# A change to a kernel

A Trainium2 kernel in raw Bass. Each change is traced through the code before it is run; then its result is given, and at the end why.

## The inputs

From the reference program:

~~~python
D_MODEL = 1024
BATCH = 1
SEQ = 512
DEPTH = 2
GRID_W = 64
GLA_HEADS = 4
GLA_DK = 64
GLA_DV = 128
GLA_RANK = 16
GLA_TAU = 16.0
GLA_CHUNK = 64
NA_HEADS = 8
NA_DH = 64
WIN_H = 8
WIN_W = 16
Q_BLOCK_W = 16
K_BLOCK_W = 32
N_EXPERTS = 32
N_GROUPS = 4
EXPERTS_PER_GROUP = N_EXPERTS // N_GROUPS
TOP_K = 2
D_EXPERT = 512
MOE_BLOCK = 128
GLA_QK_W = GLA_HEADS * GLA_DK
GLA_V_W = GLA_HEADS * GLA_DV
NA_W = NA_HEADS * NA_DH
MIX_W = GLA_V_W + NA_W
IN_W = 2 * GLA_QK_W + 2 * GLA_V_W + 2 * GLA_RANK + 3 * NA_W
EPS = 1e-6
NEG = -1e30
kernel_name = "hybrid_gla_natten_grouped_moe_encoder"
_drawn_inputs = setup_inputs
def setup_inputs(seed: int = 0) -> dict:
    key = jax.random.key(seed)
    ks = jax.random.split(key, 20)
    nrm = lambda k, s: jax.random.normal(k, s, jnp.float32)
    D = D_MODEL
    return {
        "x": nrm(ks[0], (BATCH, SEQ, D)),
        "c": nrm(ks[1], (BATCH, D)),
        "w_ada": nrm(ks[2], (DEPTH, D, 6 * D)) * (0.5 * D ** -0.5),
        "b_ada": nrm(ks[3], (DEPTH, 6 * D)) * 0.02,
        "attn_norm": 1.0 + 0.05 * nrm(ks[4], (DEPTH, D)),
        "ffn_norm": 1.0 + 0.05 * nrm(ks[5], (DEPTH, D)),
        "w_in": nrm(ks[6], (DEPTH, D, IN_W)) * D ** -0.5,
        "gla_gate_w": nrm(ks[7], (DEPTH, 2, GLA_RANK, GLA_QK_W)) * GLA_RANK ** -0.5,
        "gla_gate_b": 0.1 * nrm(ks[8], (DEPTH, 2, GLA_QK_W)),
        "gla_out_norm": 1.0 + 0.05 * nrm(ks[9], (DEPTH, GLA_DV)),
        "na_q_norm": 1.0 + 0.05 * nrm(ks[10], (DEPTH, NA_DH)),
        "na_k_norm": 1.0 + 0.05 * nrm(ks[11], (DEPTH, NA_DH)),
        "na_rpb": 0.02 * nrm(ks[12], (DEPTH, NA_HEADS, 2 * WIN_H - 1, 2 * WIN_W - 1)),
        "w_out": nrm(ks[13], (DEPTH, MIX_W, D)) * MIX_W ** -0.5,
        "router_w": nrm(ks[14], (D, N_EXPERTS)) * D ** -0.5,
        "router_b": 0.01 * nrm(ks[15], (N_EXPERTS,)),
        "w1": nrm(ks[16], (DEPTH, N_EXPERTS, D, D_EXPERT)) * D ** -0.5,
        "w3": nrm(ks[17], (DEPTH, N_EXPERTS, D, D_EXPERT)) * D ** -0.5,
        "w2": nrm(ks[18], (DEPTH, N_EXPERTS, D_EXPERT, D)) * D_EXPERT ** -0.5,
    }
def setup_inputs(seed=0):
    import zlib
    import numpy as np
    out = dict(_drawn_inputs(seed))
    spreads = {}
    factors = {'na_q_norm': 8.0, 'na_k_norm': 4.388, 'na_rpb': 8.0}
    for name, (base, spread) in spreads.items():
        noise = np.random.default_rng([zlib.crc32(name.encode()), seed]).standard_normal(out[name].shape)
        drawn = base * np.exp(spread * noise) if base else spread * noise
        out[name] = __import__('jax').numpy.asarray(drawn.astype(out[name].dtype))
    for name, factor in factors.items():
        out[name] = (out[name] * factor).astype(out[name].dtype)
    return out
~~~

## The kernel

This version passes the check below. Parts that the changes do not touch are left out, as marked.

~~~python
from contextlib import ExitStack
import concourse.bass as bass
from concourse import mybir
F32 = mybir.dt.float32
I32 = mybir.dt.int32
ALU = mybir.AluOpType
ACT = mybir.ActivationFunctionType
AX = mybir.AxisListType.X
P = 128
T = 512
D = 1024
L = 2
KD = D // P
TT = T // P
ROWS, COLS = 8, 64
# ... lines 16 to 28 left out
KEY_AT = [0, 1, 3, 4]
# ... lines 30 to 43 left out
    def at(self, l, n):
        assert self.first + n > 0
        return l * self.per + self.first + n
def tile_plan():
# ... lines 48 to 60 left out
    fill = [[("kn", 0)], [("kn", 1)], [("kn", 2)], [("kn", 3)], [("ada", 4), ("vf", 0)],
            [("vf", 1), ("vt", 0, 0), ("vt", 0, 1)],
            [("vf", 2), ("vt", 1, 0), ("vt", 1, 1), ("vf", 3), ("vt", 2, 0), ("vt", 2, 1), ("vt", 3, 0), ("vt", 3, 1)]]
    who = {"kn": "d", "ada": "d", "kms": "a", "vf": "a", "vt": "a"}
# ... lines 65 to 67 left out
            t += [(("kms", n - 1), "a")] if c == 1 and 1 <= n <= 4 else []
        t += [(k, who[k[0]]) for k in fill[n]]
    for pre in ("qn", "o"):
        ms = pre[0] + "ms"
# ... lines 72 to 82 stand in the diff
    t += [(("log_T",), "a"), (("logits",), "d"), (("rank",), "d"), (("over",), "d"), (("slot",), "d")]
    return t
def build(nc, A):
    plan = tile_plan()
    index = {key: n for n, (key, _) in enumerate(plan)}
    taken, seen = {}, {"a": 0, "d": 0}
    mean_of = {"kn": "kms", "qn": "qms", "o": "oms"}
    order = sorted(plan, key=lambda e: index[(mean_of[e[0][0]], e[0][1])] + 0.5 if e[0][0] in mean_of else index[e[0]])
    for key, who in order:
        seen[who] += 1
        taken[key] = (who, seen[who])
    with ExitStack() as ctx:
        def sb(name, shape, dt=F32):
            return ctx.enter_context(nc.sbuf_tensor(name, shape, dt))
        def sig(name, per, first=0):
            return Signal(nc, ctx, name, per, first)
        ring = sb("ring", [P, 6, 4096])
        x_sb = sb("x_sb", [P, TT, D])
        hT = sb("hT", [P, KD, T])
        pool_a = sb("pool_a", [P, 6656])
# ... lines 103 to 108 left out
        ident = sb("ident", [P, P])
# ... lines 110 to 113 left out
        after = sb("after", [P, P])
        before = sb("before", [P, P])
# ... lines 116 to 131 left out
        rsm = sb("rsm", [P, 2, 4])
# ... lines 133 to 145 left out
        qscale = sb("qscale", [P, 1])
        lo = sb("lo", [P, 4])
        tok8 = sb("tok8", [P, 8])
        flat = ring[:, :, :].rearrange("p s n -> p (s n)")
        win_w = [flat[:, i * 2048:(i + 1) * 2048].rearrange("p (k n) -> p k n", k=KD) for i in range(2)]
        ada_w = [v[:, a:a + 2048].rearrange("p (k n) -> p k n", k=KD)
                 for v, a in ((flat, 4096), (flat, 6144), (pool_b, 0), (pool_b, 2048))]
        bias_row = [brow[:, 0, :], brow[:, 1, :], pool_b[:, 4608:4864], pool_b[:, 4864:5120]]
        Z = 8192
        def z(n):
            nonlocal Z
            Z += n
# ... lines 158 to 164 stand in the diff
        bT = z(2048).rearrange("p (r n) -> p r n", r=2)
        khat = z(2048).rearrange("p (c n) -> p c n", c=TT)
        q_lev = [q_both[:, 0:1024], khat[:, 0:2, :].rearrange("p c n -> p (c n)")]
        k_lev = [k_lev0, ek2]
        sg_exp = khat
        gtab = flat[:, Z - 2048 - 8 * 265:Z - 2048].rearrange("p (h m) -> p h m", h=8)
# ... lines 171 to 173 left out
        assert Z == 6 * 4096
        cat = hT
        qT = pool_a[:, 0:1024]
        kT = pool_a[:, 1024:2048]
# ... lines 178 to 184 stand in the diff
        hgT = pool_a[:, 2048:3072].rearrange("p (u k s) -> p u k s", u=2, k=KD)
        sil = pool_a[:, 3072:4096].rearrange("p (u n) -> p u n", u=2)
        gTs = pool_a[:, 4096:4608].rearrange("p (u n) -> p u n", u=2)
        y_sb = pool_a[:, 4608:5632].rearrange("p (u n) -> p u n", u=2)
        kn = pool_b[:, 0:2048].rearrange("p (d t) -> p d t", d=4)
        vn = pool_b[:, 2048:5632].rearrange("p (n f) -> p n f", n=7)
        sq = pool_c[:, 0:1024].rearrange("p (u n) -> p u n", u=2)
        rt = pool_c[:, 1024:2048].rearrange("p (u n) -> p u n", u=2)
        lfx = pool_c[0:33, 0:512]
        xn = [[pool_c[:, a * D:(a + 1) * D] for a in (0, 1, 0, 1)],
              [pool_a[:, 2 * D:3 * D], pool_a[:, 3 * D:4 * D], pool_c[:, D:2 * D], pool_c[:, 0:D]]]
        yg = [v.rearrange("p (j n) -> p j n", j=2)
              for v in (hT[:, 0:4, :].rearrange("p k t -> p (k t)"), hT[:, 4:8, :].rearrange("p k t -> p (k t)"),
                        pool_a[:, 2048:4096], pool_a[:, 4096:6144])]
# ... lines 199 to 219 left out
        bank = [ctx.enter_context(nc.psum_tensor(f"bank{i}", [P, 512], F32)) for i in range(8)]
        rpb_pad = nc.dram_tensor("rpb_padded", [L, 8 * RPB_W + 2 * RPB_PAD], F32).ap()
        xn_dram = nc.dram_tensor("xn_rows", [T, D], F32).ap()
        y_dram = nc.dram_tensor("y_rows", [2 * T, D], F32).ap()
        tile_ready = sig("tile_ready", len(plan))
        act_took = sig("act_took", seen["a"])
        dve_took = sig("dve_took", seen["d"])
# ... lines 227 to 238 left out
        ada_in = [sig(f"ada_in{i}", 32 * (8 if i < 2 else 4), 32 * 2) for i in range(4)]
        bias_zero = sig("bias_zero", 1)
        ada_used = sig("ada_used", ADA_PIECES, 8)
        wo_in = [sig(f"wo_in{i}", 32) for i in range(2)]
# ... lines 243 to 249 stand in the diff
        la_done = sig("la_done", 4)
        dec_done = sig("dec_done", 1)
        ekx_done, khat_done = sig("ekx_done", 4), sig("khat_done", 4)
        st_done = sig("st_done", 1)
# ... lines 254 to 260 left out
        prob_done = sig("prob_done", 8)
        on_done = sig("on_done", 4)
        cat_n = sig("cat_n", 4)
# ... lines 264 to 279 left out
        def ready(eng, l, key):
            eng.wait_ge(tile_ready.s, tile_ready.at(l, index[key] + 1))
# ... lines 282 to 286 left out
        def pass_on(eng):
            eng.sem_inc(passed[id(eng)].s, 1)
        def amat_of(n):
            m, half = n // 2, n % 2
# ... lines 291 to 293 left out
        def free_bank(pe, l, key):
            n = index[key]
            if n >= RING:
                who, count = taken[plan[n - RING][0]]
                took = act_took if who == "a" else dve_took
                pe.wait_ge(took.s, took.at(l, count))
            return bank[n % RING]
# ... lines 301 to 304 left out
        def ap_of(v, off, dims):
            return bass.AP(tensor=v.tensor, offset=v.offset + off, ap=[v.ap[0]] + dims)
        def rep(v, n):
            return bass.AP(tensor=v.tensor, offset=v.offset, ap=list(v.ap) + [[0, n]])
# ... lines 309 to 323 left out
        def _(sp):
# ... lines 325 to 343 left out
            with sp.Fori(0, L) as l:
                def win_piece(m):
                    if m >= 2:
                        sp.wait_ge(tile_ready.s, tile_ready.at(l, index[last_of_piece[m - 2]] + 1))
# ... lines 348 to 376 left out
                sp.wait_ge(tile_ready.s, tile_ready.at(l, index[("qn", 3)] + 1))
# ... lines 378 to 426 left out
        def _(pe):
            def mm(out, lhsT, rhs, start, stop):
                return nc.tensor.matmul(out, lhsT, rhs, start=start, stop=stop, skip_group_check=True)
# ... lines 430 to 441 left out
            with pe.Fori(0, L) as l:
# ... lines 443 to 466 left out
                def ada_tile(n):
                    out = free_bank(pe, l, ("ada", n))
                    pe.wait_ge(ada_used.s, ada_used.at(l, 4 * (n + 1)))
                    if n in (0, 3):
                        mm(out[:, :], ones[:, :], acc[:, 0:512], True, True).then_inc(tile_ready.s, 1)
                        out = free_bank(pe, l, ("ada", n, 1))
                        mm(out[:, :], ones[:, :], acc[:, 512:1024], True, True).then_inc(tile_ready.s, 1)
                    else:
                        sum_chunk(out, n).then_inc(tile_ready.s, 1)
# ... lines 476 to 490 left out
                last.then_inc(tile_ready.s, 1)
# ... lines 492 to 497 left out
                pe.wait_ge(act_took.s, act_took.at(l, taken[("lf",)][1]))
                pe.wait_ge(gatew_in.s, gatew_in.at(l, 48))
                for c in range(TT):
                    out = free_bank(pe, l, ("z", c))
                    mm(out[:, :], lfx[:, c * P:(c + 1) * P], gatew[:, :], True, True).then_inc(tile_ready.s, 1)
# ... lines 503 to 506 left out
                for r in range(2):
                    for d in range(2):
# ... lines 509 to 512 left out
                        last.then_inc(tile_ready.s, 1)
                for c in range(2, 4):
                    token_tile(("v", 1, c), w, lambda k: hT[:, k, c * P:(c + 1) * P])
                for c in range(TT):
                    out = free_bank(pe, l, ("kx", c))
                    mm(out[:, 0:256], after[:, :], la[:, c, 0:256], True, True)
                    mm(out[:, 256:512], before[:, :], la[:, c, 256:512], True, True).then_inc(tile_ready.s, 1)
# ... lines 520 to 523 left out
                    last.then_inc(tile_ready.s, 1)
# ... lines 525 to 528 left out
                for s in range(TT - 1):
# ... lines 530 to 535 left out
                    last.then_inc(tile_ready.s, 1)
                def mean_tile(key, n, weights):
                    out = free_bank(pe, l, key)
                    pe.wait_ge(sq_done.s, sq_done.at(l, n + 1))
                    mm(out[:, :], weights[:, :], sq[:, n % 2, :], True, True).then_inc(tile_ready.s, 1)
                def level_tiles(lev, kv, qv, mean_of=None):
                    for m in range(2):
                        outs = [free_bank(pe, l, ("P", lev, 2 * m + half)) for half in range(2)]
                        for n in range(4):
                            at = (n % 2) * T + (2 * m + n // 2) * P
                            for half in range(2):
                                rows = slice(64 * half, 64 * half + 64)
                                last = mm(outs[half][:, n * P:(n + 1) * P], kv[rows, at:at + P], qv[rows, at:at + P],
                                          True, True)
                                if n == 3:
                                    last.then_inc(tile_ready.s, 1)
# ... lines 552 to 557 left out
                for n, lev in enumerate(LEVELS):
# ... lines 559 to 562 left out
                    while done < len(plan) and plan[done][0][0] in FILLERS:
# ... lines 564 to 570 left out
                        else:
                            out = free_bank(pe, l, key)
                            pe.wait_ge(act_took.s, act_took.at(l, taken[("vf", key[1])][1]))
                            for n7 in range(4 * key[2], min(4 * key[2] + 4, 7)):
                                last = nc.tensor.transpose(out[:, (n7 % 4) * P:(n7 % 4 + 1) * P],
                                                           ekx[:, key[1] % 2, n7 * 64:n7 * 64 + P], ident[:, :])
                            last.then_inc(tile_ready.s, 1)
                        done += 1
                for i, ms in ((0, None), (1, 0), (2, 1), (3, 2), (None, 3)):
                    if i is not None:
                        feature_tile(("qn", i), piece(10 + i // 2), (i % 2) * P)
# ... lines 582 to 584 left out
                pe.wait_ge(dve_took.s, dve_took.at(l, taken[("P", 0, TT - 1)][1]))
                pe.wait_ge(st_done.s, st_done.at(l, 1))
                for i, ms in ((0, None), (1, 0), (2, 1), (3, 2), (None, 3)):
                    if i is not None:
                        out = free_bank(pe, l, ("o", i))
                        for c in range(TT):
                            o = out[:, c * P:(c + 1) * P]
                            mm(o, v_tm[:, c, i * P:(i + 1) * P], amat[:, c, i, :], True, False)
                            last = mm(o, st[:, c, i * P:(i + 1) * P], qd[:, i, c * P:(c + 1) * P], False, True)
# ... lines 594 to 613 stand in the diff
                            for cb in (2 * i, 2 * i + 1):
# ... lines 615 to 636 stand in the diff
                    pe.wait_ge(wo_in[m % 2].s, wo_in[m % 2].at(l, 16 * (m // 2 + 1)))
                    for kind, tt in LAST_Y if m == 3 else [("y", t) for t in range(TT)]:
                        if kind == "y":
                            token_tile(("y", m, tt), ada_w[m % 2], lambda k: cat[:, k, tt * P:(tt + 1) * P])
# ... lines 641 to 643 left out
                out = free_bank(pe, l, ("log_T",))
                for k in range(KD):
                    for tt in range(TT):
                        last = mm(out[tt * NE:(tt + 1) * NE, 0:P], rw_sb[:, k, :], hT[:, k, tt * P:(tt + 1) * P],
                                  k == 0, k == KD - 1)
                last.then_inc(tile_ready.s, 1)
                out = free_bank(pe, l, ("logits",))
                pe.wait_ge(act_took.s, act_took.at(l, taken[("log_T",)][1]))
                nc.tensor.transpose(out[:, 0:P], log_T, ident[:, :]).then_inc(tile_ready.s, 1)
                out = free_bank(pe, l, ("rank",))
# ... lines 654 to 664 left out
                last.then_inc(tile_ready.s, 1)
# ... lines 666 to 669 left out
                mm(out[:, NE:NE + 1], nov, ones[0:NE, 0:1], True, True).then_inc(tile_ready.s, 1)
# ... lines 671 to 674 left out
                last.then_inc(tile_ready.s, 1)
# ... lines 676 to 736 left out
        def _(act):
# ... lines 738 to 742 left out
            F = nc.scalar.activation
# ... lines 744 to 748 left out
            F(ctmp[:, :], c_sb[:, :], ACT.Exp, scale=-1.0).then_inc(c_act.s, 1)
            for l0 in range(L):
# ... lines 751 to 755 left out
                for half in range(2):
                    rows = slice(64 * half, 64 * half + 64)
# ... lines 758 to 770 left out
            with act.Fori(0, L) as l:
# ... lines 772 to 812 left out
                for d in range(2):
# ... lines 814 to 818 left out
                    F(qT[:, d * T:(d + 1) * T], b[:, :], ACT.Copy, scale=0.125).then_inc(act_took.s, 1)
                for d in range(2):
                    b = tile(("k", d))
                    F(kT[:, d * T:(d + 1) * T], b[:, :], ACT.Copy).then_inc(act_took.s, 1)
                b = tile(("lf",))
                act.wait_ge(dve_took.s, dve_took.at(l, taken[("ada", 0)][1]))
                F(lfx[0:32, :], b[0:32, :], ACT.Copy).then_inc(act_took.s, 1)
                def take_v(m, c0, c1):
                    for c in range(c0, c1):
                        b = tile(("v", m, c))
                        F(v_tm[:, c, m * 256:(m + 1) * 256], b[:, 0:256], ACT.Copy).then_inc(act_took.s, 1)
                def take_gate(h):
                    b = tile(("g", h))
                    F(sg[:, h, :], b[:, :], ACT.Copy).then_inc(act_took.s, 1)
                take_v(0, 0, TT)
                for c in range(TT):
# ... lines 835 to 840 left out
                    F(t1, t1, ACT.Ln, bias=one_c[:, 0:1]).then_inc(ln_done.s, 1)
                take_v(1, 0, 2)
                for r in range(2):
                    for d in range(2):
                        b = tile(("b", r, d))
                        F(bT[:, r, d * T:(d + 1) * T], b[:, :], ACT.Copy).then_inc(act_took.s, 1)
                act.wait_ge(act_took.s, act_took.at(l, taken[("b", 1, 1)][1]))
                take_v(1, 2, TT)
                for c in range(TT):
# ... lines 850 to 852 left out
                    F(ekx[:, c % 2, :], b[:, :], ACT.Exp, scale=TAU_INV).then_inc(act_took.s, 1)
                for r in range(2):
                    to = slice(64 * r, 64 * r + 64)
                    for half in range(2):
                        rows = slice(64 * half, 64 * half + 64)
# ... lines 858 to 863 left out
                def level_exp(n):
                    act.wait_ge(diff_q.s, diff_q.at(l, n + 1))
                    F(eq, eq, ACT.Exp, scale=TAU_INV).then_inc(exp_q.s, 1)
                    act.wait_ge(diff_k.s, diff_k.at(l, n + 1))
                    F(k_lev[n % 2], k_lev[n % 2], ACT.Exp, scale=TAU_INV).then_inc(exp_k.s, 1)
                take_gate(0), take_gate(1)
                level_exp(0)
                for c in range(TT):
                    b = tile(("P", 7, c))
                    F(amat_of(c), b[:, :].rearrange("p (c d i) -> p c d i", c=2, d=2), ACT.Copy
                      ).then_inc(act_took.s, 1)
                take_gate(2), take_gate(3)
                def squares(key, n):
                    b = tile(key)
                    if n >= 2:
                        ms = {"kn": "kms", "qn": "qms", "o": "oms"}
                        prev = [(a, i) for a in ("kn", "qn", "o") for i in range(4)][n - 2]
                        act.wait_ge(tile_ready.s, tile_ready.at(l, index[(ms[prev[0]], prev[1])] + 1))
                    F(sq[:, n % 2, :], b[:, :], ACT.Square).then_inc(sq_done.s, 1)
                def scales(key, n):
                    b = tile(key)
                    if n >= 2:
                        prev = [(a, i) for a in ("kn", "qn", "o") for i in range(4)][n - 2]
                        act.wait_ge(dve_took.s, dve_took.at(l, taken[prev][1]))
                    F(rt[:, n % 2, :], b[:, :], ACT.Ln, bias=eps_c[:, 0:1],
                      scale=1.0 if n < 8 else 1.0 / 128).then_inc(act_took.s, 1)
                    act.wait_ge(act_took.s, act_took.at(l, taken[key][1]))
                    F(rt[:, n % 2, :], rt[:, n % 2, :], ACT.Exp, scale=-0.5).then_inc(rt_done.s, 1)
                level_exp(1)
                for n, lev in enumerate(LEVELS):
                    if n < 5:
                        level_exp(n + 2)
                    if n == 6:
                        act.wait_ge(tile_ready.s, tile_ready.at(l, index[("P", LEVELS[5], TT - 1)] + 1))
                        F(sg_exp, sg[:, :, :], ACT.Exp, scale=-1.0).then_inc(gexp_done.s, 1)
                    at = index[("P", lev, TT - 1)] + 1
                    while plan[at][0][0] in FILLERS:
# ... lines 901 to 904 left out
                        elif key[0] != "ada":
                            b = tile(key)
                            f = key[1]
                            if key[0] == "vf":
                                if f >= 2:
                                    act.wait_ge(tile_ready.s, tile_ready.at(l, index[("vt", f - 2, 1)] + 1))
                                F(ekx[:, f % 2, :].rearrange("p (c r) -> p r c", r=ROWS),
                                  b[:, :].rearrange("p (r c) -> p r c", c=COLS), ACT.Copy).then_inc(act_took.s, 1)
                            else:
                                n0, n1 = 4 * key[2], min(4 * key[2] + 4, 7)
                                F(vn[:, n0:n1, f * P:(f + 1) * P],
                                  b[:, 0:(n1 - n0) * P].rearrange("p (n f) -> p n f", f=P), ACT.Copy
                                  ).then_inc(act_took.s, 1)
# ... lines 918 to 920 left out
                act.wait_ge(tile_ready.s, tile_ready.at(l, index[("vt", 3, 1)] + 1))
# ... lines 922 to 925 left out
                for pre, n0 in (("qn", 4), ("o", 8)):
# ... lines 927 to 930 left out
                        if i < 2:
                            squares((pre, i + 2), n0 + i + 2)
                for h in range(11):
# ... lines 934 to 940 stand in the diff
                        g = h - 2
                        for i in range(2):
                            b = tile(("PT", g, i))
                            F(PT_sb[:, g % 2, 2 * i:2 * i + 2, :].rearrange("p c n -> p (c n)"), b[:, :], ACT.Copy
                              ).then_inc(act_took.s, 1)
                    if h >= 4 and h % 2 == 0:
                        d = (h - 4) // 2
                        act.wait_ge(on_done.s, on_done.at(l, d + 1))
                        src = ap_of(bank[6 + d % 2][:, :], T - 1, [[-1, ROWS], [-ROWS, COLS]])
                        F(cat[:, 4 + d, :].rearrange("p (r c) -> p r c", c=COLS), src, ACT.Copy).then_inc(cat_n.s, 1)
                norm(2)
                b = tile(("log_T",))
                F(log_T, b[:, 0:P], ACT.Copy).then_inc(act_took.s, 1)
                b = tile(("logits",))
                F(R["score"], b[:, 0:128], ACT.Exp, scale=-1.0).then_inc(route_exp.s, 1)
# ... lines 956 to 958 left out
                def up_exp(u, G):
                    act.wait_ge(blk["up_ready"].s, blocks(G, 1))
                    act.wait_ge(blk["gT_ready"].s, blocks(G, -1))
                    F(sil[:, u, 0:256], bank[2 + u][:, 0:256], ACT.Exp, scale=-1.0).then_inc(blk["up_exp"].s, 1)
                def take(u, G):
                    act.wait_ge(blk["gT_ready"].s, blocks(G, 1))
                    F(gTs[:, u, :], bank[4 + u][:, 0:256], ACT.Copy).then_inc(blk["gTs_done"].s, 1)
# ... lines 966 to 978 left out
        def _(dve):
# ... lines 980 to 1055 left out
            with dve.Fori(0, L) as l:
# ... lines 1057 to 1068 left out
                def shift_tile(which, tt):
# ... lines 1070 to 1074 left out
                    last.then_inc(dve_took.s, 1)
# ... lines 1076 to 1096 left out
                dve.wait_ge(tile_ready.s, tile_ready.at(l, index[("x", 1, TT - 1, 1)] + 1))
# ... lines 1098 to 1100 left out
                V.tensor_copy(g1_bc[:, 0:512], b[:, :]).then_inc(dve_took.s, 1)
                V.tensor_copy(g1_bc[:, 512:1024], ready(dve, l, ("ada", 0, 1))[:, :]).then_inc(dve_took.s, 1)
                ada_chunk(1)
                b = tile(("ada", 1))
                V.tensor_copy(B2[:, :], b[:, 0:8]).then_inc(dve_took.s, 1)
                ada_chunk(2)
                b = tile(("ada", 2))
                V.scalar_tensor_tensor(out=A2[:, :], in0=b[:, 0:8], scalar=1.0, in1=par[:, 0:8], op0=ALU.add,
                                       op1=ALU.mult).then_inc(dve_took.s, 1)
                ada_sum(12, 13)
                for c in range(TT):
                    b = tile(("z", c))
                    dve.wait_ge(ln_done.s, ln_done.at(l, c + 1))
                    V.scalar_tensor_tensor(out=la[:, c, :], in0=b[:, :], scalar=0.0, in1=rt[:, c % 2, :],
                                           op0=ALU.min, op1=ALU.subtract).then_inc(dve_took.s, 1)
                    dve.wait_ge(dve_took.s, dve_took.at(l, taken[("z", c)][1]))
# ... lines 1117 to 1125 left out
                dve.wait_ge(act_took.s, act_took.at(l, taken[("b", 1, 1)][1]))
                level_diff(0)
                for c in range(TT):
                    b = tile(("kt", c))
                    dve.wait_ge(act_took.s, act_took.at(l, taken[("kx", c)][1]))
                    V.tensor_tensor(khat[:, c, :].rearrange("p (r n) -> p r n", r=2),
                                    ekx[:, c % 2, :].rearrange("p (r n) -> p r n", r=2), again(b[:, 0:256], 2),
                                    ALU.mult).then_inc(dve_took.s, 1)
                    dve.wait_ge(dve_took.s, dve_took.at(l, taken[("kt", c)][1]))
                    dve.sem_inc(khat_done.s, 1)
                for i in range(2):
                    b = ready(dve, l, ("ada", 3, i) if i else ("ada", 3))
                    V.tensor_copy(g2_bc[:, i * 512:(i + 1) * 512], b[:, :]).then_inc(dve_took.s, 1)
                dve.wait_ge(dec_done.s, dec_done.at(l, 1))
                for s in range(TT - 1):
                    b = tile(("U", s))
                    for r, c, to in ((0, s, s + 1), (1, TT - 1 - s, TT - 2 - s)):
                        rows = slice(64 * r, 64 * r + 64)
# ... lines 1144 to 1151 left out
                    last.then_inc(dve_took.s, 1)
                    dve.wait_ge(dve_took.s, dve_took.at(l, taken[("U", s)][1]))
                V.tensor_tensor(qd[:, :, :], qd[:, :, :], q_all, ALU.mult).then_inc(st_done.s, 1)
                dve.wait_ge(st_done.s, st_done.at(l, 1))
                def level_q(n):
                    dve.wait_ge(exp_q.s, exp_q.at(l, n + 1))
                    if n >= 2:
                        dve.wait_ge(tile_ready.s, tile_ready.at(l, index[("P", LEVELS[n - 2], TT - 1)] + 1))
# ... lines 1160 to 1163 left out
                def key_tile(i):
                    b = tile(("kn", i))
# ... lines 1166 to 1170 left out
                    ).then_inc(dve_took.s, 1)
                level_q(0)
                for n, lev in enumerate(LEVELS):
                    if n < 6:
                        level_q(n + 1)
                    for c in range(TT):
                        b = tile(("P", lev, c))
                        if n == 0:
                            dve.wait_ge(act_took.s, act_took.at(l, taken[("P", 7, c)][1]))
                        pass_on(dve)
                        V.copy_predicated(out=amat_of(c), mask=again(again(lvl[:, lev, :], 2), 2),
                                          data=b[:, :].rearrange("p (c d i) -> p c d i", c=2, d=2)
                                          ).then_inc(dve_took.s, 1)
                        if c == 1 and 1 <= n <= 4:
                            key_tile(n - 1)
                    dve.wait_ge(dve_took.s, dve_took.at(l, taken[("P", lev, TT - 1)][1]))
                    at = index[("P", lev, TT - 1)] + 1
                    while plan[at][0][0] in FILLERS:
                        key = plan[at][0]
                        at += 1
                        if key[0] == "ada":
                            b = tile(key)
                            V.tensor_copy(B1[:, :], b[:, 0:8]).then_inc(dve_took.s, 1)
                    ada_sum(16 + n)
                ada_sum(23)
# ... lines 1196 to 1210 stand in the diff
                        dve.wait_ge(gexp_done.s, gexp_done.at(l, 1))
                    step(V.tensor_scalar(sg_exp[:, i, :], sg_exp[:, i, :], 1.0, None, ALU.add))
                    step(V.reciprocal(sg_exp[:, i, :], sg_exp[:, i, :]))
                    last = V.tensor_tensor(sg[:, i, :], sg[:, i, :], sg_exp[:, i, :], ALU.mult)
                last.then_inc(gate_done.s, 1)
                b = tile(("ada", 5))
                V.scalar_tensor_tensor(out=A1[:, :], in0=b[:, 0:8], scalar=1.0, in1=par[:, 8:16], op0=ALU.add,
                                       op1=ALU.mult).then_inc(dve_took.s, 1)
                for i in range(4):
                    b = tile(("o", i))
                    dve.wait_ge(rt_done.s, rt_done.at(l, 8 + i + 1))
                    V.scalar_tensor_tensor(out=cat[:, i, :], in0=b[:, :], scalar=par[:, 16:17], in1=rt[:, i % 2, :],
                                           op0=ALU.mult, op1=ALU.mult).then_inc(dve_took.s, 1)
                    dve.wait_ge(dve_took.s, dve_took.at(l, taken[("o", i)][1]))
                    last = V.tensor_tensor(cat[:, i, :], cat[:, i, :], sg[:, i, :], ALU.mult)
                last.then_inc(cat_g.s, 1)
                for h in range(9):
                    if h < 8:
                        dve.wait_ge(bm_done.s, bm_done.at(l, h + 1))
                        for cb in range(4):
                            if cb % 2 == 0:
# ... lines 1232 to 1238 stand in the diff
                                last.then_inc(dve_took.s, 1)
                        dve.wait_ge(dve_took.s, dve_took.at(l, taken[("S", h, 1)][1]))
                        V.tensor_scalar(nmx[:, h % 2, :], mx[:, h % 2, :], -1.0, None, ALU.mult
                                        ).then_inc(smax_done.s, 1)
                    if h >= 1:
# ... lines 1244 to 1251 stand in the diff
                    tmp = pool_c[:, (tt % 2) * 256:(tt % 2 + 1) * 256]
                    V.tensor_tensor(tmp, b[:, 0:256], g1_bc[:, cols], ALU.mult).then_inc(dve_took.s, 1)
                    dve.wait_ge(dve_took.s, dve_took.at(l, taken[("y", m, tt)][1]))
                    last = V.tensor_tensor(x_sb[:, tt, cols], x_sb[:, tt, cols], tmp, ALU.add)
# ... lines 1256 to 1277 left out
                V.tensor_scalar(score, score, 1.0, None, ALU.add).then_inc(dve_took.s, 1)
                dve.wait_ge(dve_took.s, dve_took.at(l, taken[("logits",)][1]))
# ... lines 1280 to 1315 left out
                V.tensor_copy(cntT[0:NE, 0:1], b[0:NE, 160:161]).then_inc(dve_took.s, 1)
                dve.wait_ge(dve_took.s, dve_took.at(l, taken[("rank",)][1]))
# ... lines 1318 to 1330 left out
                V.tensor_copy(total[:, 0:1], b[:, NE:NE + 1]).then_inc(dve_took.s, 1)
                dve.wait_ge(dve_took.s, dve_took.at(l, taken[("over",)][1]))
# ... lines 1333 to 1355 left out
                V.tensor_tensor(oblk, oblk, rep(tok8[:, :], NBLK), ALU.mult).then_inc(slot1h.s, 1)
# ... lines 1357 to 1363 left out
                V.tensor_scalar(slot_row[:, :], b[:, 0:NBLK], 2.0, half_row[:, 0:1], ALU.mult, ALU.add
                                ).then_inc(dve_took.s, 1)
                dve.wait_ge(dve_took.s, dve_took.at(l, taken[("slot",)][1]))
# ... lines 1367 to 1405 left out
                def gate_y(u, G, pair):
                    dve.wait_ge(blk["y_ready"].s, blocks(G, 1))
                    dve.wait_ge(blk["y_free"].s, blocks(G, -1))
                    for nh in range(2):
                        rows = slice(64 * nh, 64 * nh + 64)
# ... lines 1411 to 1437 left out
        def _(pool):
            G_ = nc.gpsimd
# ... lines 1440 to 1445 left out
            G_.memset(pool_b[:, 4608:5120], 0.0).then_inc(bias_zero.s, 1)
# ... lines 1447 to 1459 left out
            G_.iota(io_8[:, :], pattern=[[-1, EG]], base=EG, channel_multiplier=0)
            link0(G_.iota(io_t[:, :], pattern=[[T, 2], [P, TT]], base=-NONE, channel_multiplier=1))
            link0(G_.iota(io_e[:, :], pattern=[[SLOTS, NE]], base=0, channel_multiplier=0))
            G_.tensor_copy(iota_s[:, :], io_f[:, 0:64])
            G_.tensor_copy(iota8[:, 0:EG], io_8[:, :])
            G_.tensor_copy(iota4[:, :], io_8[:, 4:8])
            G_.tensor_copy(tok8[:, :], io_t[:, :])
            link0(G_.tensor_copy(iota_e[:, :], io_e[:, :]))
            pool.sem_inc(consts_p.s, 1)
            with pool.Fori(0, L) as l:
                pool.wait_ge(act_took.s, act_took.at(l, taken[("b", 1, 1)][1]))
                for n, lev in enumerate(LEVELS):
                    if n >= 2:
                        pool.wait_ge(tile_ready.s, tile_ready.at(l, index[("P", LEVELS[n - 2], TT - 1)] + 1))
                    hh = 1 << lev
                    e = k_lev[n % 2].rearrange("p (n a h) -> p n a h", a=2, h=hh)
                    f, g = (bT[:, r, :].rearrange("p (n a h) -> p n a h", a=2, h=hh) for r in range(2))
                    G_.tensor_tensor(e[:, :, 0, :], rep(f[:, :, 0, hh - 1], hh), f[:, :, 0, :], ALU.subtract)
                    G_.tensor_tensor(e[:, :, 1, :], rep(g[:, :, 1, 0], hh), g[:, :, 1, :], ALU.subtract
# ... lines 1479 to 1491 stand in the diff
                    if h >= 2:
                        pool.wait_ge(smax_done.s, smax_done.at(l, h - 1))
                    for m in range(3):
                        src = ap_of(gtab[:, h, :], RPB_PAD - 8 * m, [[1, 32], [31, ROWS]])
                        last = G_.tensor_tensor(bm[:, h % 2, m, :].rearrange("p (c r) -> p c r", r=ROWS), src,
                                                rep(wneg[:, m, :], ROWS), ALU.add)
# ... lines 1498 to 1502 left out
                pass_on(pool)
                pairs0 = pool.value_load(pairs[0:1, 0:1], min_val=0, max_val=L * NBLK // 2)
                G0 = pairs0 * 2
                def gather(u, G, row):
                    pool.wait_ge(blk["xg_T"].s, blocks(G, -1))
                    pass_on(pool)
                    G_.tensor_copy(tok_now[:, u:u + 1], slot_tok[:, bass.ds(row, 1)]).then_inc(tok_set.s, 1)
                    pool.wait_ge(tok_set.s, G + 1)
                    pass_on(pool)
                    G_.indirect_dma_start(xg[:, u, :], None, xn_dram, bass.IndirectOffsetOnAxis(tok_now[:, u:u + 1], 0),
                                          bounds_check=T - 1, oob_is_err=False).then_inc(gathered[u].s, 16)
                def scatter(u, G, row):
                    pool.wait_ge(blk["y_evac"].s, blocks(G, 1))
                    pass_on(pool)
                    G_.tensor_copy(row_now[:, u:u + 1], slot_row[:, bass.ds(row, 1)]).then_inc(row_set.s, 1)
                    pool.wait_ge(row_set.s, G + 1)
                    pass_on(pool)
                    G_.indirect_dma_start(y_halves, bass.IndirectOffsetOnAxis(row_now[:, u:u + 1], 0), y_sb[:, u, :],
                                          None, bounds_check=4 * T - 1, oob_is_err=False).then_inc(y_stored[u].s, 16)
# ... lines 1522 to 1529 left out
                G_.memset(pool_b[:, 4608:5120], 0.0).then_inc(bias_zero.s, 1)
# ... lines 1531 to 1558 left out
~~~

## The check

Each version is built for the chip and then run in the instruction-level simulator with its race detector on. The run must end, and the outputs must be finite and agree with the reference within bounds. A version can fail by a data race, a semaphore race, a deadlock, NaN or inf, wrong values, a read of memory that it has not written, or a refusal by the build. The simulator fills memory that was never written with NaN and refuses most reads of bytes that still belong to an earlier tile.

## Change 1, to the kernel above

~~~diff
--- before.py
+++ after.py
@@ -72,11 +72,11 @@
         t += [((pre, 0), "d"), ((pre, 1), "d"), ((ms, 0), "a")]
         t += [((pre, 2), "d"), ((ms, 1), "a"), ((pre, 3), "d"), ((ms, 2), "a"), ((ms, 3), "a")]
         t += [(("ada", 5), "d")] if pre == "qn" else []
-    for h in range(10):
-        if h < 8:
-            t += [(("S", h, i), "d") for i in range(2)]
-        if h >= 2:
-            t += [(("PT", h - 2, i), "a") for i in range(2)]
+    for d in range(5):
+        if d < 4:
+            t += [(("S", 2 * d + r, i), "d") for i in range(2) for r in range(2)]
+        if d >= 1:
+            t += [(("PT", 2 * d - 2 + r, i), "a") for r in range(2) for i in range(2)]
     t += [(("y", m, tt), "d") for m in range(3) for tt in range(TT)]
     for kind, tt in LAST_Y:
         t += [(("y", 3, tt), "d")] if kind == "y" else [(("x", 2, tt, h), "ad"[h]) for h in range(2)]
@@ -158,7 +158,7 @@
             return flat[:, Z - n:Z]
         eq, ek2, q_both, k_lev0 = z(1024), z(1024), z(2048), z(1024)
         wlf = ek2[:, 0:256].rearrange("p (k n) -> p k n", k=KD)
-        qnz = flat[:, 8192:8192 + 4096].rearrange("p (d r t) -> p d r t", d=4, r=2)
+        qn = flat[:, 8192:8192 + 2048].rearrange("p (d t) -> p d t", d=4)
         la = z(2048).rearrange("p (c n) -> p c n", c=TT)
         amat = la.rearrange("p c n -> p (c n)").rearrange("p (c h i) -> p c h i", c=TT, h=4)
         ekx = z(1024).rearrange("p (u n) -> p u n", u=2)
@@ -178,7 +178,7 @@
         q_all = q_both.rearrange("p (h n) -> p h n", h=4)
         qd = pool_a[:, 2560:4608].rearrange("p (h n) -> p h n", h=4)
         st = pool_a[:, 4608:6656].rearrange("p (c n) -> p c n", c=TT)
-        P_sb = pool_a[:, 0:3072].rearrange("p (u c n) -> p u c n", u=3, c=4)
+        P_sb = pool_a[:, 0:4096].rearrange("p (u c n) -> p u c n", u=4, c=4)
         PT_sb = pool_a[:, 4096:6144].rearrange("p (u c n) -> p u c n", u=2, c=4)
         log_T = pool_a[:, 1024:1152]
         xg = pool_a[0:SLOTS, 0:2048].rearrange("p (u n) -> p u n", u=2)
@@ -243,7 +243,6 @@
         rstd_done = sig("rstd_done", 8)
         xn_done = sig("xn_done", 8)
         xn_stored = [sig(f"xn_stored{i}", 32) for i in range(2)]
-        zeroed_n = sig("zeroed_n", 1)
         ln_done = sig("ln_done", 4)
         gexp_done, gate_done = sig("gexp_done", 1), sig("gate_done", 1)
         sg_done = sig("sg_done", 1)
@@ -594,20 +593,34 @@
                         last.then_inc(tile_ready.s, 1)
                     if ms is not None:
                         mean_tile(("oms", ms), 8 + ms, ones)
-                for h in range(11):
-                    if h < 8:
-                        d, r = h // 2, h % 2
-                        if r == 0:
-                            pe.wait_ge(dve_took.s, dve_took.at(l, taken[("qn", d)][1]))
+                for n in range(6):
+                    if n < 4:
+                        pe.wait_ge(dve_took.s, dve_took.at(l, taken[("qn", n)][1]))
                         for i in range(2):
-                            out = free_bank(pe, l, ("S", h, i))
+                            outs = [free_bank(pe, l, ("S", 2 * n + r, i)) for r in range(2)]
                             for cb in (2 * i, 2 * i + 1):
                                 q0 = T - P * (cb + 1)
-                                last = mm(out[:, (cb % 2) * 256:(cb % 2 + 1) * 256], qnz[:, d, r, q0:q0 + P],
-                                          kn[:, d, KEY_AT[cb] * 64:KEY_AT[cb] * 64 + 256], True, True)
-                            last.then_inc(tile_ready.s, 1)
-                    if 2 <= h < 10:
-                        g = h - 2
+                                for r in range(2):
+                                    rows = slice(64 * r, 64 * r + 64)
+                                    last = mm(outs[r][:, (cb % 2) * 256:(cb % 2 + 1) * 256], qn[rows, n, q0:q0 + P],
+                                              kn[rows, n, KEY_AT[cb] * 64:KEY_AT[cb] * 64 + 256], True, True)
+                                    if cb % 2:
+                                        last.then_inc(tile_ready.s, 1)
+                    if n >= 2:
+                        d = n - 2
+                        pe.wait_ge(act_took.s, act_took.at(l, taken[("PT", 2 * d + 1, 1)][1]))
+                        if d >= 2:
+                            pe.wait_ge(cat_n.s, cat_n.at(l, d - 1))
+                        for cb in range(4):
+                            q0 = T - P * (cb + 1)
+                            for half in range(2):
+                                for r in range(2):
+                                    g = 2 * d + r
+                                    last = mm(bank[6 + d % 2][64 * r:64 * r + 64, q0:q0 + P],
+                                              vn[:, KEY_AT[cb] + 2 * half, g * 64:(g + 1) * 64],
+                                              PT_sb[:, r, cb, half * P:(half + 1) * P], half == 0, half == 1)
+                        last.then_inc(on_done.s, 1)
+                    for g in (2 * n - 2, 2 * n - 1) if 1 <= n < 5 else ():
                         pe.wait_ge(prob_done.s, prob_done.at(l, g + 1))
                         for i in range(2):
                             out = free_bank(pe, l, ("PT", g, i))
@@ -615,22 +628,8 @@
                                 for half in range(2):
                                     last = nc.tensor.transpose(
                                         out[:, (cb % 2) * 256 + half * P:(cb % 2) * 256 + (half + 1) * P],
-                                        P_sb[:, g % 3, cb, half * P:(half + 1) * P], ident[:, :])
+                                        P_sb[:, g % 4, cb, half * P:(half + 1) * P], ident[:, :])
                             last.then_inc(tile_ready.s, 1)
-                    if h >= 3:
-                        g = h - 3
-                        d, r = g // 2, g % 2
-                        pe.wait_ge(act_took.s, act_took.at(l, taken[("PT", g, 1)][1]))
-                        if r == 0 and d >= 2:
-                            pe.wait_ge(cat_n.s, cat_n.at(l, d - 1))
-                        for cb in range(4):
-                            q0 = T - P * (cb + 1)
-                            for half in range(2):
-                                last = mm(bank[6 + d % 2][64 * r:64 * r + 64, q0:q0 + P],
-                                          vn[:, KEY_AT[cb] + 2 * half, g * 64:(g + 1) * 64],
-                                          PT_sb[:, g % 2, cb, half * P:(half + 1) * P], half == 0, half == 1)
-                        if r == 1:
-                            last.then_inc(on_done.s, 1)
                 pe.wait_ge(cat_g.s, cat_g.at(l, 1))
                 pe.wait_ge(cat_n.s, cat_n.at(l, 4))
                 for m in range(4):
@@ -934,7 +933,7 @@
                     if h < 8:
                         act.wait_ge(smax_done.s, smax_done.at(l, h + 1))
                         for cb in range(4):
-                            last = F(P_sb[:, h % 3, cb, :], P_sb[:, h % 3, cb, :], ACT.Exp,
+                            last = F(P_sb[:, h % 4, cb, :], P_sb[:, h % 4, cb, :], ACT.Exp,
                                      bias=nmx[:, h % 2, cb:cb + 1], accum_out=sm[:, h % 2, cb:cb + 1])
                         last.then_inc(sexp_done.s, 1)
                     if 2 <= h < 10:
@@ -1196,15 +1195,12 @@
                 def query_tile(i):
                     b = tile(("qn", i))
                     dve.wait_ge(rt_done.s, rt_done.at(l, 4 + i + 1))
-                    for half in range(2):
-                        rows = slice(64 * half, 64 * half + 64)
-                        last = V.scalar_tensor_tensor(
-                            out=ap_of(qnz[rows, i, half, :], T - 1, [[-1, ROWS], [-ROWS, COLS]]),
-                            in0=b[rows, :].rearrange("p (r c) -> p r c", c=COLS), scalar=qscale[rows, 0:1],
-                            in1=rt[rows, i % 2, :].rearrange("p (r c) -> p r c", c=COLS), op0=ALU.mult, op1=ALU.mult)
-                    last.then_inc(dve_took.s, 1)
+                    V.scalar_tensor_tensor(
+                        out=ap_of(qn[:, i, :], T - 1, [[-1, ROWS], [-ROWS, COLS]]),
+                        in0=b[:, :].rearrange("p (r c) -> p r c", c=COLS), scalar=qscale[:, 0:1],
+                        in1=rt[:, i % 2, :].rearrange("p (r c) -> p r c", c=COLS), op0=ALU.mult, op1=ALU.mult
+                    ).then_inc(dve_took.s, 1)
                 step(V.tensor_scalar(qscale[:, :], par[:, 17:18], 0.125, None, ALU.mult))
-                dve.wait_ge(zeroed_n.s, zeroed_n.at(l, 1))
                 for i in range(4):
                     query_tile(i)
                     if i == 0:
@@ -1232,7 +1228,7 @@
                                 b = tile(("S", h, cb // 2))
                                 pass_on(dve)
                             last = V.tensor_tensor_reduce(
-                                out=P_sb[:, h % 3, cb, :], in0=b[:, (cb % 2) * 256:(cb % 2 + 1) * 256],
+                                out=P_sb[:, h % 4, cb, :], in0=b[:, (cb % 2) * 256:(cb % 2 + 1) * 256],
                                 in1=bm[:, h % 2, MASK_OF[cb], :], scale=1.0, scalar=3.0 * NEG,
                                 op0=ALU.add, op1=ALU.max, accum_out=mx[:, h % 2, cb:cb + 1])
                             if cb % 2:
@@ -1244,8 +1240,10 @@
                         g = h - 1
                         dve.wait_ge(sexp_done.s, sexp_done.at(l, g + 1))
                         step(V.reciprocal(rsm[:, g % 2, :], sm[:, g % 2, :]))
-                        V.tensor_tensor(P_sb[:, g % 3, :, :], P_sb[:, g % 3, :, :], rep(rsm[:, g % 2, :], 256), ALU.mult
-                                        ).then_inc(prob_done.s, 1)
+                        for cb in range(4):
+                            last = V.tensor_scalar(P_sb[:, g % 4, cb, :], P_sb[:, g % 4, cb, :],
+                                                   rsm[:, g % 2, cb:cb + 1], None, ALU.mult)
+                        last.then_inc(prob_done.s, 1)
                 def add_y(m, tt):
                     b = tile(("y", m, tt))
                     cols = slice(m * 256, (m + 1) * 256)
@@ -1479,13 +1477,6 @@
                                      ).then_inc(diff_k.s, 1)
                     pool.wait_ge(exp_k.s, exp_k.at(l, n + 1))
                     G_.tensor_tensor(k_lev[n % 2], k_lev[n % 2], kT, ALU.mult).then_inc(lev_k.s, 1)
-                pool.wait_ge(tile_ready.s, tile_ready.at(l, index[("P", 0, TT - 1)] + 1))
-                pass_on(pool)
-                for half in range(2):
-                    rows = slice(64 * (1 - half), 64 * (1 - half) + 64)
-                    last = G_.memset(qnz[rows, :, half, :], 0.0)
-                last.then_inc(zeroed_n.s, 1)
-                pool.wait_ge(zeroed_n.s, zeroed_n.at(l, 1))
                 pool.wait_ge(gtab_in.s, gtab_in.at(l, 16 * 8))
                 pool.wait_ge(gate_done.s, gate_done.at(l, 1))
                 for h in range(8):
~~~

### Trace

1. Hunks in order.
   - Plan: S and PT keys are re-ordered by pairs of heads; touches `index`, `taken` and the bank ring.
   - `qnz` (ring 8192:12288) becomes `qn` (8192:10240).
   - `P_sb` grows from 3 to 4 slots, pool_a 0:4096.
   - Signal `zeroed_n` goes.
   - PE: the loop runs over head pairs, with S as two 64-row matmuls in two banks, then ON (banks 6 and 7), then PT.
   - ACT: `h % 4`.
   - DVE `query_tile`: one 128-partition write into `qn`, and the wait on `zeroed_n` goes.
   - DVE softmax: `h % 4`; the normalisation becomes four `tensor_scalar` instructions.
   - Pool: two memsets and their waits go.

2. Plan order against PE order. With a = `index[("S",0,0)]`, d=0 gives S(0,0)=a, S(1,0)=a+1, S(0,1)=a+2, S(1,1)=a+3. d=1 gives S(2,0)=a+4, S(3,0)=a+5, S(2,1)=a+6, S(3,1)=a+7, then PT(0,0) to PT(1,1) = a+8 to a+11. The PE at n=0 takes `outs` for i=0 as S(0,0) and S(1,0). It increments at cb=1 for r=0 and then r=1, and repeats this for i=1. At n=1 come the four S tiles and then PT of g=0,1. At n=4 there are no S tiles, but ON of d=2 and PT of g=6,7; at n=5 only ON of d=3. The `tile_ready` increments therefore follow the plan, and TensorE matmuls complete in program order by the Trainium skill's TensorE page.

3. Row tiles and banks. r=0 uses partitions 0-63 and r=1 uses 64-127, so these are different row tiles that can run at once. The Trainium skill's PSUM page says that two row tiles must not write one bank together. Here `outs[0]` and `outs[1]` have adjacent indices and so lie in different ring banks. No collision arises between them.

4. Does `qn` overwrite data still in use, now that the wait on `("P", 0, TT - 1)` and `zeroed_n` is gone? The range 8192:10240 is `eq` plus `ek2`. `ek2` is `k_lev[1]`, last read by the PE at n=5. DVE takes each P tile through `tile(...)` and ends the level loop with `dve.wait_ge(dve_took.s, dve_took.at(l, taken[("P", lev, TT - 1)][1]))`, so it has seen those matmuls finish. The Pool writes to `ek2` come before them through `lev_k`. `eq` is last consumed by DVE in `level_q(6)`, after `exp_q`; that work feeds the last P tiles, which DVE also waited for. The removed Pool wait loses nothing here.

5. Are all bytes of `qn` written before S reads them? `query_tile(i)` writes 128 partitions by ROWS*COLS = 512 columns, backwards from T-1, for each i. The PE waits `taken[("qn", n)]` before each pair. Every byte is written. The old zero half is not needed, because each matmul contracts only its own 64 rows.

6. `P_sb[3]` is pool_a 3072:4096, inside `qd` (2560:4608). Is `qd` still read? The PE reads it in the o tiles, and DVE takes all four o tiles before its softmax loop, so those reads are done. Later, `xn[1][1]` has the same bytes, but ACT reaches `norm(2)` only after evacuating PT(7,1), whose transposes read `P_sb[3]`. That closes.

7. DVE counters. `order` sorts by `index`, apart from kn, qn and o, and `seen[who] += 1` numbers the keys. Let k be the number of "d" entries before S(0,0). The new numbers are `taken[S(0,0)]`=k+1, `taken[S(1,0)]`=k+2, `taken[S(0,1)]`=k+3, `taken[S(1,1)]`=k+4. In the old plan S(0,1) was k+2.
   Does DVE take the tiles in the new order? Its loop is `for h in range(9)`, with `for cb in range(4)`, `b = tile(("S", h, cb // 2))` and `if cb % 2: last.then_inc(dve_took.s, 1)`. The diff changes only the `P_sb` slot there. At h=0 it takes S(0,0) at cb=0,1 and increments to k+1, then takes S(0,1) at cb=2,3 and increments to k+2.

8. The next instruction at h=0 is `dve.wait_ge(dve_took.s, dve_took.at(l, taken[("S", h, 1)][1]))`, which now asks for k+3. Every earlier "d" key has been taken once by then, so the count stands at k+2.
   Can another increment supply the missing one? `dve_took` is raised by DVE's own instructions, and the next one in its stream is for S(1,0) at h=1, behind this wait. DVE waits on itself. `at` is `l * self.per + self.first + n`, so no offset hides the difference. This happens at l=0, in the first head.

9. Do the other engines free it? `smax_done` for h=0 comes after the stuck wait, so ACT stops at `act.wait_ge(smax_done.s, smax_done.at(l, h + 1))`. The PE then stops at `prob_done` for g=0. Pool stops at h=2 on `smax_done`. None of them increments `dve_took`.

10. Could a race be met first, since the bank counts are also shifted? S(3,1) at a+7 reuses the bank of S(1,0) if RING is 6 (its definition is left out), after `taken[S(1,0)]`=k+2. That count is reached by S(0,1) being taken while S(1,0) is unread. The PE may therefore overwrite an unread tile. But DVE never gets to read S(1,0), and two PE writes to the bank are in order. S(2,1) at a+6 waits for k+1, which truly is S(0,0). No unordered pair executes.

11. The remaining places lie beyond the stop. PT evacuation on ACT runs g by g and i by i, which agrees with the plan, so `act_took` has no such shift. ON of d waits for `taken[("PT", 2 * d + 1, 1)]`, and `PT_sb[:, r]` holds both heads, since g % 2 equals r. The wait that protects `PT_sb` from ACT's next pair lies in unprinted lines, or follows from PE order: PT of the next pair is issued after ON of d. The four `tensor_scalar` instructions take a [P,1] fp32 scalar from SBUF, which is legal on VectorE, and `step` orders the reciprocal ahead of them.

12. Weighing. The shift in `taken` against DVE's unchanged take order makes DVE wait for k+3 with k+2 reached, on every schedule. The bank-reuse hazard is latent and hidden behind the stop. Nothing in the operands suggests a build refusal ahead of it. The forecast is a hang in the first softmax head of the first layer.

Verdict before the run: it deadlocks (chance of passing: 2 in 100).

### Result

The version deadlocked.

~~~text
DeadlockException: Deadlock detected!
simulate(): machine quiescent with 17 timeline(s) still parked — deadlock:
  Core 0: DVE waits for an instruction of its own.
  The program has branches, so an instruction said to be still to come may never run.
  Core 0: DVE is stuck at I-5406 (TensorScalarPtr, kernel.py:1237): dve_took (Sem102) is 65 and must be >= 66. DVE I-4068 (TensorScalarPtr, kernel.py:1072) adds 1 on each pass of its loop, and DVE is stuck in that loop at I-5406;
~~~

## Trying a fix

Steps 7 and 8 found this fault. The message's `TensorScalarPtr` at line 1237 is the `nmx` instruction behind the wait on `taken[("S", h, 1)]`: `dve_took` at 65 is their k+2, and the 66 demanded is their k+3. A repair must number S tiles as DVE takes them, head by head, while `index` keeps the paired PE order.

~~~diff
--- before.py
+++ after.py
@@ -88,5 +88,9 @@
     taken, seen = {}, {"a": 0, "d": 0}
     mean_of = {"kn": "kms", "qn": "qms", "o": "oms"}
-    order = sorted(plan, key=lambda e: index[(mean_of[e[0][0]], e[0][1])] + 0.5 if e[0][0] in mean_of else index[e[0]])
+    def take_at(key):
+        if key[0] == "S":
+            return index[("S", 2 * (key[1] // 2), 0)] + 2 * (key[1] % 2) + key[2]
+        return index[(mean_of[key[0]], key[1])] + 0.5 if key[0] in mean_of else index[key]
+    order = sorted(plan, key=lambda e: take_at(e[0]))
     for key, who in order:
         seen[who] += 1
~~~

Each pair's four S tiles now get k+1 to k+4 as S(0,0), S(0,1), S(1,0), S(1,1), so the wait asks for k+2, and `free_bank` waits for the true reader of each bank. No total changes. Followed through all eight heads with a likely ring of six, the PE, DVE and ACT waits form no cycle. What remains is a fault that the stop hid, such as a left-out wait relying on the old order or the removed `zeroed_n`. Chance of passing: 84 in 100.

The patched version passed the check.

The run confirms the renumbering: all heads of both layers finish and no race is reported; the patched version was not run on a chip. It cures the fault and gives up nothing of the change, for the paired PE order stays. The PT tiles need no such mend, since ACT takes them in plan order. The bank-release half of the patch was not tested alone, and the ring of six was a guess at a left-out line. The sentence before the patch that says what a repair must do is too strong: what is needed is that the numbering and DVE's order of taking agree, so a DVE loop rewritten to take the S tiles in plan order, with its waits to match, could also serve; that was not tried.

## Why change 1 failed

A count in `taken` is right only if `order` numbers the keys in the sequence in which their consumer takes them. The plan fixes the PE's order, and change 1 altered it without altering DVE's. Before the change the plan listed S(h,0) and S(h,1) side by side, head after head, so both orders agreed. A chip would hang too: the wait is unsatisfiable, a cause that the Trainium skill's page on debugging hangs names.

The trace in hindsight. The forecast was right, and steps 7 and 8 decided it.

Step 10 rested on RING, which is left out. Step 6 leaned on the unprinted `norm`, and step 11 left the `PT_sb` guard partly to unprinted lines, though its argument from PE order holds.

The second hazard, in step 10, was a release of S(1,0)'s bank at k+2 before DVE reads it. The patched version lacks it, since S(1,0) is numbered k+3 there. The passing run raises no objection to the accesses closed in steps 3 to 6 and 11.

To carry over. When a change reorders a plan from which semaphore counts are derived, recount each consumer's targets against the order in which that consumer's own loop takes the tiles, including its waits on its own counter.
